# Feed-forward weight combinations (T1 to T4) moved from GpSimd to VectorE and interleaved with the split stream

A Trainium2 kernel in raw Bass, reviewed for correctness before it was run.

## The reference

~~~python
import math
import jax, jax.numpy as jnp
from jax import lax
import numpy as np
D_MODEL = 2048
BATCH = 1
SEQ = 512
DEPTH = 1
ATTN_HEADS = 8
ATTN_QK_DIM = 64
ATTN_V_DIM = 2 * ATTN_QK_DIM
ATTN_QK_WIDTH = ATTN_HEADS * 2 * ATTN_QK_DIM
ATTN_WIDTH = ATTN_HEADS * ATTN_V_DIM
Q_BLOCK = 128
MLSTM_HEADS = 4
MLSTM_QK_DIM = 128
MLSTM_V_DIM = 256
MLSTM_QK_WIDTH = MLSTM_HEADS * MLSTM_QK_DIM
MLSTM_WIDTH = MLSTM_HEADS * MLSTM_V_DIM
CONV_WIDTH = 4
CHUNK = 64
N_MEM = 256
CROSS_HEADS = 4
CROSS_HEAD_DIM = 128
CROSS_WIDTH = CROSS_HEADS * CROSS_HEAD_DIM
D_FF = 4 * D_MODEL
EPS = 1e-6
IN_WIDTHS = (ATTN_QK_WIDTH, ATTN_QK_WIDTH, ATTN_WIDTH, 2 * MLSTM_QK_WIDTH, MLSTM_WIDTH, MLSTM_WIDTH, MLSTM_HEADS, MLSTM_HEADS, D_MODEL, D_MODEL)
IN_WIDTH = sum(IN_WIDTHS)
kernel_name = "hybrid_diffattn_mlstm_gated_block"
def rms_norm(x, g):
    xf = x.astype(jnp.float32)
    y = xf * lax.rsqrt(jnp.mean(xf * xf, axis=-1, keepdims=True) + EPS)
    return (y * g.astype(jnp.float32)).astype(x.dtype)
def split_cols(z):
    idx, acc = [], 0
    for w in IN_WIDTHS[:-1]:
        acc += w
        idx.append(acc)
    return jnp.split(z, idx, axis=-1)
def causal_conv(u, w, b):
    c = u.shape[-1]
    out = lax.conv_general_dilated(u, w[:, None, :].astype(u.dtype), window_strides=(1,), padding=[(CONV_WIDTH - 1, 0)], dimension_numbers=('NWC', 'WIO', 'NWC'), feature_group_count=c)
    return out + b
def diff_attention(q, k, v, lam, slopes):
    b_, s_ = q.shape[:2]
    nb = s_ // Q_BLOCK
    scale = ATTN_QK_DIM ** -0.5
    q_blocks = q.reshape(b_, nb, Q_BLOCK, ATTN_HEADS, 2, ATTN_QK_DIM).swapaxes(0, 1)
    starts = jnp.arange(nb, dtype=jnp.int32) * Q_BLOCK
    k_pos = jnp.arange(s_, dtype=jnp.int32)
    v32 = v.astype(jnp.float32)
    def block(args):
        q_blk, start = args
        q_pos = start + jnp.arange(Q_BLOCK, dtype=jnp.int32)
        dist = q_pos[:, None] - k_pos[None, :]
        bias = -slopes[:, None, None] * dist.astype(jnp.float32)
        s = jnp.einsum('bqhmd,bkhmd->bhmqk', q_blk, k).astype(jnp.float32) * scale + bias[None, :, None]
        s = jnp.where(dist >= 0, s, -jnp.inf)
        p = jax.nn.softmax(s, axis=-1)
        w = p[:, :, 0] - lam * p[:, :, 1]
        return jnp.einsum('bhqk,bkhd->bqhd', w, v32)
    out = lax.map(block, (q_blocks, starts))
    return out.swapaxes(0, 1).reshape(b_, s_, ATTN_HEADS, ATTN_V_DIM)
def mlstm(q, k, v, i_pre, f_pre):
    b_, s_, h_, dk = q.shape
    dv = v.shape[-1]
    nc = s_ // CHUNK
    def chunks(t):
        return t.astype(jnp.float32).swapaxes(1, 2).reshape(b_, h_, nc, CHUNK, *t.shape[3:])
    q = chunks(q)
    k = chunks(k) * (dk ** -0.5)
    v = chunks(v)
    log_i = chunks(i_pre)
    log_f = jax.nn.log_sigmoid(chunks(f_pre))
    b = jnp.cumsum(log_f, axis=-1)
    g = b[..., -1]
    causal = jnp.tril(jnp.ones((CHUNK, CHUNK), dtype=bool))
    d = jnp.where(causal, b[..., :, None] - b[..., None, :] + log_i[..., None, :], -jnp.inf)
    a = g[..., None] - b + log_i
    m_loc = jnp.max(a, axis=-1)
    wa = jnp.exp(a - m_loc[..., None])
    c_loc = jnp.einsum('bhcsk,bhcsv->bhckv', wa[..., None] * k, v)
    n_loc = jnp.einsum('bhcs,bhcsk->bhck', wa, k)
    def step(carry, inp):
        c, n, m = carry
        c_l, n_l, m_l, g_c = inp
        m_new = jnp.maximum(g_c + m, m_l)
        a_old = jnp.exp(g_c + m - m_new)
        a_new = jnp.exp(m_l - m_new)
        c_new = a_old[..., None, None] * c + a_new[..., None, None] * c_l
        n_new = a_old[..., None] * n + a_new[..., None] * n_l
        return (c_new, n_new, m_new), (c, n, m)
    init = (jnp.zeros((b_, h_, dk, dv), jnp.float32), jnp.zeros((b_, h_, dk), jnp.float32), jnp.zeros((b_, h_), jnp.float32))
    xs = (jnp.moveaxis(c_loc, 2, 0), jnp.moveaxis(n_loc, 2, 0), jnp.moveaxis(m_loc, 2, 0), jnp.moveaxis(g, 2, 0))
    _, (c_prev, n_prev, m_prev) = lax.scan(step, init, xs)
    c_prev = jnp.moveaxis(c_prev, 0, 2)
    n_prev = jnp.moveaxis(n_prev, 0, 2)
    m_prev = jnp.moveaxis(m_prev, 0, 2)
    m_inter = b + m_prev[..., None]
    m_j = jnp.maximum(m_inter, jnp.max(d, axis=-1))
    w_inter = jnp.exp(m_inter - m_j)
    qk = jnp.einsum('bhcjd,bhcsd->bhcjs', q, k) * jnp.exp(d - m_j[..., None])
    num = w_inter[..., None] * jnp.einsum('bhcjk,bhckv->bhcjv', q, c_prev) + jnp.einsum('bhcjs,bhcsv->bhcjv', qk, v)
    den = w_inter * jnp.einsum('bhcjk,bhck->bhcj', q, n_prev) + jnp.sum(qk, axis=-1)
    h = num / jnp.maximum(jnp.abs(den), jnp.exp(-m_j))[..., None]
    return h.reshape(b_, h_, s_, dv).swapaxes(1, 2)
def setup_inputs(seed: int = 0) -> dict:
    key = jax.random.key(seed)
    ks = iter(jax.random.split(key, 40))
    f32 = jnp.float32
    def normal(shape, scale):
        return jax.random.normal(next(ks), shape, f32) * scale
    def gain(shape):
        return 1.0 + normal(shape, 0.02)
    L = DEPTH
    return {
        "x": normal((BATCH, SEQ, D_MODEL), 1.0),
        "mem": normal((BATCH, N_MEM, D_MODEL), 1.0),
        "norm_mix": gain((L, D_MODEL)),
        "w_in": normal((L, D_MODEL, IN_WIDTH), D_MODEL ** -0.5),
        "b_igate": normal((L, MLSTM_HEADS), 0.1),
        "b_fgate": jnp.broadcast_to(jnp.linspace(3.0, 6.0, MLSTM_HEADS, dtype=f32), (L, MLSTM_HEADS)) + normal((L, MLSTM_HEADS), 0.1),
        "conv_w": normal((L, CONV_WIDTH, 2 * MLSTM_QK_WIDTH), CONV_WIDTH ** -0.5),
        "conv_b": normal((L, 2 * MLSTM_QK_WIDTH), 0.02),
        "lam_q1": normal((L, ATTN_QK_DIM), 0.1),
        "lam_k1": normal((L, ATTN_QK_DIM), 0.1),
        "lam_q2": normal((L, ATTN_QK_DIM), 0.1),
        "lam_k2": normal((L, ATTN_QK_DIM), 0.1),
        "attn_norm": gain((L, ATTN_V_DIM)),
        "mlstm_norm": gain((L, MLSTM_WIDTH)),
        "w_attn_br": normal((L, ATTN_WIDTH, D_MODEL), ATTN_WIDTH ** -0.5),
        "w_mlstm_br": normal((L, MLSTM_WIDTH, D_MODEL), MLSTM_WIDTH ** -0.5),
        "w_out": normal((L, D_MODEL, D_MODEL), D_MODEL ** -0.5),
        "norm_cross": gain((L, D_MODEL)),
        "norm_mem": gain((L, D_MODEL)),
        "w_cq": normal((L, D_MODEL, CROSS_WIDTH), D_MODEL ** -0.5),
        "w_ckv": normal((L, D_MODEL, 2 * CROSS_WIDTH), D_MODEL ** -0.5),
        "w_co": normal((L, CROSS_WIDTH, D_MODEL), CROSS_WIDTH ** -0.5),
        "norm_mlp": gain((L, D_MODEL)),
        "w_up": normal((L, D_MODEL, D_FF), D_MODEL ** -0.5),
        "w_down": normal((L, D_FF, D_MODEL), D_FF ** -0.5),
        "norm_final": gain((D_MODEL,)),
    }
def reference(x, mem, norm_mix, w_in, b_igate, b_fgate, conv_w, conv_b, lam_q1, lam_k1, lam_q2, lam_k2, attn_norm, mlstm_norm, w_attn_br, w_mlstm_br, w_out, norm_cross, norm_mem, w_cq, w_ckv, w_co, norm_mlp, w_up, w_down, norm_final):
    b_, s_, _ = x.shape
    n_mem = mem.shape[1]
    slopes = jnp.exp2(-8.0 * jnp.arange(1, ATTN_HEADS + 1, dtype=jnp.float32) / ATTN_HEADS)
    for l in range(DEPTH):
        h = rms_norm(x, norm_mix[l])
        z = h @ w_in[l]
        aq, ak, av, mqk, mv, mo, mi, mf, ga, gm = split_cols(z)
        lam_init = 0.8 - 0.6 * math.exp(-0.3 * l)
        lam = (jnp.exp(jnp.dot(lam_q1[l], lam_k1[l]).astype(jnp.float32))
               - jnp.exp(jnp.dot(lam_q2[l], lam_k2[l]).astype(jnp.float32)) + lam_init)
        att = diff_attention(aq.reshape(b_, s_, ATTN_HEADS, 2, ATTN_QK_DIM),
                             ak.reshape(b_, s_, ATTN_HEADS, 2, ATTN_QK_DIM),
                             av.reshape(b_, s_, ATTN_HEADS, ATTN_V_DIM), lam, slopes)
        att = rms_norm(att, attn_norm[l]) * (1.0 - lam_init)
        att = att.reshape(b_, s_, ATTN_WIDTH).astype(x.dtype)
        mqk = jax.nn.silu(causal_conv(mqk, conv_w[l], conv_b[l]))
        mq, mk = jnp.split(mqk, 2, axis=-1)
        hm = mlstm(mq.reshape(b_, s_, MLSTM_HEADS, MLSTM_QK_DIM),
                   mk.reshape(b_, s_, MLSTM_HEADS, MLSTM_QK_DIM),
                   mv.reshape(b_, s_, MLSTM_HEADS, MLSTM_V_DIM),
                   mi + b_igate[l], mf + b_fgate[l])
        hm = rms_norm(hm, mlstm_norm[l].reshape(MLSTM_HEADS, MLSTM_V_DIM))
        hm = (hm.reshape(b_, s_, MLSTM_WIDTH) * jax.nn.sigmoid(mo.astype(jnp.float32))).astype(x.dtype)
        y = jax.nn.sigmoid(ga) * (att @ w_attn_br[l]) + jax.nn.sigmoid(gm) * (hm @ w_mlstm_br[l])
        x = x + y @ w_out[l]
        hc = rms_norm(x, norm_cross[l])
        mn = rms_norm(mem, norm_mem[l])
        cq = (hc @ w_cq[l]).reshape(b_, s_, CROSS_HEADS, CROSS_HEAD_DIM)
        ck, cv = jnp.split(mn @ w_ckv[l], 2, axis=-1)
        ck = ck.reshape(b_, n_mem, CROSS_HEADS, CROSS_HEAD_DIM)
        cv = cv.reshape(b_, n_mem, CROSS_HEADS, CROSS_HEAD_DIM)
        cs = jnp.einsum('bqhd,bkhd->bhqk', cq, ck).astype(jnp.float32) * (CROSS_HEAD_DIM ** -0.5)
        cp = jax.nn.softmax(cs, axis=-1)
        co = jnp.einsum('bhqk,bkhd->bqhd', cp, cv.astype(jnp.float32)).reshape(b_, s_, CROSS_WIDTH).astype(x.dtype)
        x = x + co @ w_co[l]
        hf = rms_norm(x, norm_mlp[l])
        x = x + jnp.square(jax.nn.relu(hf @ w_up[l])) @ w_down[l]
    return rms_norm(x, norm_final)
_drawn_inputs = setup_inputs
def setup_inputs(seed=0):
    import zlib
    import numpy as np
    out = dict(_drawn_inputs(seed))
    spreads = {}
    factors = {'norm_mix': 3.127,
     'b_igate': 64.0,
     'conv_b': 8.0,
     'lam_k1': 8.0,
     'lam_q2': 8.0,
     'attn_norm': 7.312,
     'mlstm_norm': 8.0,
     'norm_cross': 8.0,
     'norm_mem': 8.0,
     'norm_mlp': 9.848,
     'norm_final': 7.45}
    for name, (base, spread) in spreads.items():
        noise = np.random.default_rng([zlib.crc32(name.encode()), seed]).standard_normal(out[name].shape)
        drawn = base * np.exp(spread * noise) if base else spread * noise
        out[name] = __import__('jax').numpy.asarray(drawn.astype(out[name].dtype))
    for name, factor in factors.items():
        out[name] = (out[name] * factor).astype(out[name].dtype)
    return out
~~~

## The kernel before

This version passed the check below.

Parts that the change does not touch are left out, as marked.

~~~python
import math
from contextlib import ExitStack
import numpy as np
import concourse.bass as bass
from concourse import mybir
F32 = mybir.dt.float32
F32R = mybir.dt.float32r
ACT = mybir.ActivationFunctionType
ALU = mybir.AluOpType
AX = mybir.AxisListType.X
P = 128
SEQ = 512
D = 2048
NT = SEQ // P
KD = D // P
MEM = 256
MT = MEM // P
HEADS = 8
QK = 64
MH = 4
MV = 256
CH = 4
CONV = 4
D_FF = 4 * D
EPS = 1e-6
LAM_INIT = 0.8 - 0.6 * math.exp(-0.3 * 0)
BLK = 512
GR = 4
FF_CHUNK = 512
FF_ROUNDS = 7
BR_TILES = 8
MASKED = -1.0e30
C_Q, C_V, C_MQK, C_MV, C_MO = 0, 2048, 3072, 4096, 5120
C_IF, C_GATES = 6144, 6152
G_CKV, G_QK, G_V, G_GATE, G_MO, G_MQK, G_MV = 0, 8, 24, 32, 64, 72, 80
G_ABR, G_MBR, G_OUT, G_CQ, G_CO, G_FF = 88, 96, 104, 120, 124, 128
B_CKV, B_QK, B_V, B_GATE, B_MO, B_MQK, B_MV = 0, 2, 6, 8, 16, 18, 20
B_ABR, B_MBR, B_OUT, B_CQ, B_CO, B_FF = 22, 26, 30, 34, 35, 39
PRODUCTS = ("P1", "P2", "P6", "P7", "P5", "P4", "P3")
WITH_UP = ("P1", "U", "P2", "P6", "U", "P7", "P5", "U", "P4", "P3", "U")
LAND = {"P1": (0, 0), "P2": (0, 0), "P6": (1, 0), "P7": (1, 1), "P5": (1, 1), "P4": (1, 0), "P3": (0, 1)}
FRESH = ("P1", "P2", "P7")
LAST = ("P1", "P2", "P6", "P7", "P5", "Y", "P4", "Y", "P3", "Y", "Y")
C_LAST = 2 * FF_ROUNDS + 1
RING = 4
U_FIRST = 12
PER_ROUND = 44
def set_first(s):
    return U_FIRST + 11 * s
def set_units(s, last=False):
    return LAST if last and s == 1 else WITH_UP
def uses_before(blk, m):
# ... lines 53 to 62 left out
def hybrid_layer(nc, x, mem, norm_mix, w_in, b_igate, b_fgate, conv_w, conv_b, lam_q1, lam_k1, lam_q2, lam_k2,
# ... lines 64 to 66 left out
    KB = 1024
    NG = NT * MH
# ... lines 69 to 108 left out
    RAW = cursor[0]
    V_MIX, V_MEM, V_CROSS, V_MLP, V_TAP, V_CB, V_ATT, V_ML, N_VEC = 0, 16, 32, 48, 64, 96, 104, 105, 113
# ... lines 111 to 113 left out
    A = RAW + 64 * KB
# ... lines 115 to 122 left out
    R = A + 64 * KB
# ... lines 124 to 148 left out
    S = R2 + 32 * KB + 256
# ... lines 150 to 179 left out
    CK = S + 14 * KB
# ... lines 181 to 187 left out
    acc = [nc.alloc_psum_tensor(f"acc{m}", [P, BLK], F32) for m in range(4)]
    aux = [nc.alloc_psum_tensor(f"aux{m}", [P, BLK], F32) for m in range(4)]
    gates_dram = nc.dram_tensor("gates_scratch", [10, P, 4 * SEQ], F32).ap()
# ... lines 191 to 249 left out
    z_banks = (aux[0:2], aux[2:4], acc[0:2], acc[2:4])
    def quarter(s, name):
        slot, c = {"P1": (2, 0), "P5": (2, 0), "P7": (2, 1), "P2": (3, 0), "P4": (3, 0), "P3": (3, 1)}[name]
        return wide[slot][:, :, cols(c, BLK)]
    def four_back(s, pos, last=False):
        units = set_units(s, last)
        if pos >= 4:
# ... lines 257 to 270 left out
    def _(sp):
        def load(n, slot, src, turn=0, per=0):
            if n >= 4:
                sp.wait_ge(lo_ready, turn * per + (n - 3))
            sp.dma_start(raw[slot][:], src).then_inc(raw_loaded[slot], 16)
        for t in range(MT):
            sp.dma_start(mem_sb[:, t, :], mem_v[:, t, :]).then_inc(m_loaded[t], 16)
# ... lines 278 to 305 left out
        def gate_tile(k):
            if 2 <= k < KD + 2:
                sp.wait_ge(bank_free[(k - 2) % 4], freed(B_ABR + (k - 2) // 4, (k - 2) % 4))
            elif k >= KD + 2:
                sp.wait_ge(ys_ready, k - 1 - KD)
            sp.dma_start(gate_in[k % 2][:], gates_dram[k // 4, :, cols(k % 4, SEQ)]).then_inc(gate_loaded[k % 2], 16)
# ... lines 312 to 343 left out
        def load_up(slot, c, part, g):
            q = 2 * part + g
            sp.dma_start(raw[slot][:], w_up_v[:, GR * q:GR * q + GR, ds(c * FF_CHUNK, BLK)]).then_inc(raw_loaded[slot], 16)
        def load_down(slot, c, k, s):
            sp.dma_start(wide[slot][:], w_down_v[:, ds(c * 4 + 2 * k, 2), cols(s % 2, 2 * BLK)]).then_inc(raw_loaded[slot], 16)
        for slot in range(2):
            sp.wait_ge(lo_ready, G_FF - 3 + slot)
# ... lines 351 to 354 left out
        for slot in range(2):
            sp.wait_ge(unit_lo, 2 * slot + 2)
            load_up(slot, 1, 0, slot)
        def down_set(t, s, last=False):
            before, half = t * PER_ROUND + set_first(s - 1), s + 3
            sp.wait_ge(unit_lo, before + 7)
            load_down(2, 2 * t + s // 2, 0, s)
            sp.wait_ge(unit_lo, before + 9)
            if last and s == 1:
                load_down(0, C_LAST, 0, 0)
            else:
                load_up(0, 2 * t + half // 2, half % 2, 0)
            sp.wait_ge(unit_lo, before + 10)
            load_down(3, 2 * t + s // 2, 1, s)
            sp.wait_ge(unit_lo, before + 11)
            if last and s == 1:
                load_down(1, C_LAST, 1, 0)
            else:
                load_up(1, 2 * t + half // 2, half % 2, 1)
        for s in range(4):
            down_set(0, s)
        with sp.Fori(1, FF_ROUNDS) as t:
            for s in range(4):
                down_set(t, s)
        for s in range(2):
            down_set(FF_ROUNDS, s, last=True)
        first = FF_ROUNDS * PER_ROUND + set_first(1)
        sp.wait_ge(unit_lo, first + LAST.index("P5") + 1)
        load_down(2, C_LAST, 0, 1)
        sp.wait_ge(unit_used, first)
        sp.dma_start(gain_f[:], norm_final.partition_broadcast(P)).then_inc(fin_loaded, 16)
        sp.wait_ge(unit_lo, first + LAST.index("P3") + 1)
        load_down(3, C_LAST, 1, 1)
        for t in range(NT):
# ... lines 389 to 392 left out
        sp.wait_ge(out_stored, 2 * NT * 16)
    @block.gpsimd
    def _(pool):
        step = Steps(pool, pool_step)
        step(nc.gpsimd.memset(ident[:], 0.0))
        nc.gpsimd.affine_select(out=ident[:], in_=ident[:], compare_op=ALU.not_equal, fill=1.0, base=0,
                                pattern=[[-1, P]], channel_multiplier=1).then_inc(pool_const, 1)
        nc.gpsimd.memset(eps_att[:], P * EPS)
        nc.gpsimd.memset(eps_ml[:], MV * EPS)
        step(nc.gpsimd.memset(half_neg[:], -0.5))
        nc.gpsimd.memset(ones[:], 1.0).then_inc(pool_const, 1)
        step(nc.gpsimd.memset(tri[:], 1.0))
        nc.gpsimd.affine_select(out=tri[:], in_=tri[:], compare_op=ALU.is_ge, fill=0.0, base=0,
                                pattern=[[1, P]], channel_multiplier=-1).then_inc(pool_const, 1)
        step(nc.gpsimd.memset(above[:], 0.0))
        nc.gpsimd.affine_select(out=above[:], in_=above[:], compare_op=ALU.is_ge, fill=MASKED, base=0,
                                pattern=[[1, P]], channel_multiplier=-1).then_inc(pool_const, 1)
        inv = int(QK ** 0.5)
        step(nc.gpsimd.iota(alibi[:], pattern=[[inv, SEQ]], base=-inv * (SEQ - P), channel_multiplier=-inv,
                            allow_small_or_imprecise_dtypes=True))
        nc.gpsimd.affine_select(out=alibi[:], in_=alibi[:], compare_op=ALU.is_ge, fill=MASKED, base=SEQ - P,
                                pattern=[[-1, SEQ]], channel_multiplier=1).then_inc(pool_const, 1)
        def inv_rms(out_ap, var, sums, width, done):
            step(nc.gpsimd.tensor_scalar(var, sums, 1.0 / width, EPS, ALU.mult, ALU.add))
            nc.gpsimd.tensor_tensor(out_ap, var, half_neg[:, 0:var.shape[1]], ALU.pow).then_inc(done, 1)
        for t in range(MT):
            pool.wait_ge(mem_ss, t + 1)
            inv_rms(rs_mem[:, t:t + 1], var_mem[:, t:t + 1], ss_mem[:, t:t + 1], D, mem_rs)
        for t in range(NT):
            pool.wait_ge(x_ss, t + 1)
            inv_rms(rs_x[:, t:t + 1], var_x[:, t:t + 1], ss_x[:, t:t + 1], D, x_rs)
        def inv_rms_loop(turns, sums, eps, var, out_ap, ready, done):
            base = step.n
            with pool.Fori(0, turns) as i:
                step.turn = i
                pool.wait_ge(ready, i + 1)
                step(nc.gpsimd.tensor_tensor(var[:], sums[:], eps[:], ALU.add))
                nc.gpsimd.tensor_tensor(out_ap[:], var[:], half_neg[:, 0:1], ALU.pow).then_inc(done, 1)
            step.turn, step.n = 0, base + turns
        inv_rms_loop(HEADS * NT, o_ms, eps_att, o_var, o_rs, att_ms, att_rs)
        inv_rms_loop(NG, h_ms, eps_ml, h_var, h_rs, h_sq, h_rs_ok)
        pool.wait_ge(c_stat, 1)
        inv_rms(c_rs[:], c_var[:], c_sum[:], D, c_rs_ok)
        def mixed_weights(name, s, t, first, units):
            n = 4 * s + {"T1": 0, "T2": 1, "T3": 2, "T4": 3}[name]
            if name == "T1":
                pool.wait_ge(unit_lo, t * PER_ROUND + (first + 1))
                ins = nc.gpsimd.tensor_tensor(quarter(s, "P5"), quarter(s, "P7"), quarter(s, "P1"), ALU.subtract)
            elif name == "T2":
                pool.wait_ge(raw_loaded[3], t * 64 + (512 + 16 * (2 + s)))
                pool.wait_ge(mix_w_ready, t * 16 + n)
                ins = nc.gpsimd.tensor_tensor(t2[:], quarter(s, "P3"), quarter(s, "P5"), ALU.subtract)
            elif name == "T3":
                ins = nc.gpsimd.tensor_tensor(quarter(s, "P7"), quarter(s, "P3"), quarter(s, "P7"), ALU.subtract)
            else:
                pool.wait_ge(unit_lo, t * PER_ROUND + (first + units.index("P2") + 1))
                pool.wait_ge(mix_w_ready, t * 16 + n)
                ins = nc.gpsimd.tensor_tensor(quarter(s, "P4"), quarter(s, "P2"), t2[:], ALU.subtract)
            ins.then_inc(mix_w_ready, 1)
        def down_round(t, last=False):
            for s in range(2 if last else 4):
                for name in ("T1", "T2", "T3", "T4"):
                    mixed_weights(name, s, t, set_first(s), set_units(s, last))
        down_round(0)
        with pool.Fori(1, FF_ROUNDS) as t:
            down_round(t)
        down_round(FF_ROUNDS, last=True)
        for t in range(NT):
            pool.wait_ge(f_stat, t + 1)
            inv_rms(f_rs[:, t:t + 1], f_var[:, t:t + 1], f_sum[:, t:t + 1], D, f_rs_ok)
    @block.scalar
    def _(act):
        step = Steps(act, act_step)
        def split(n, turn=0, per=0):
            act.wait_ge(raw_loaded[n % 4], turn * (per * 4) + (n // 4 + 1) * 16)
            if n >= 2:
                act.wait_ge(granule_used, turn * per + (n - 1))
            nc.scalar.activation(whi[n % 2][:], raw[n % 4][:], ACT.Copy).then_inc(hi_ready, 1)
        def evac(blk, m, n_last, dst, src, turn=0, last_bank=3):
            wait_bank(act, blk, m, n_last, turn, last_bank=last_bank)
            nc.scalar.activation(dst, src, ACT.Copy).then_inc(bank_free[m], 1)
        def transposed_hi(k, full, bank, dst, gain, done):
            act.wait_ge(full, k + 1)
            nc.scalar.activation(dst, bank, ACT.Identity, scale=vec[:, gain + k:gain + k + 1]).then_inc(done, 1)
        def memory_squares(t):
            act.wait_ge(m_loaded[t], 16)
            nc.scalar.activation(mem_junk[t][:], mem_sb[:, t, :], ACT.Square, accum_out=ss_mem[:, t:t + 1]).then_inc(mem_ss, 1)
        def memory_hi(first):
            for k in range(first, first + 4):
                transposed_hi(k, memT_full, aux[k % 4][:, 0:MEM], memT_hi[:, k, :], V_MEM, memT_hi_ok)
        def x_squares(t):
            act.wait_ge(x_loaded[t], 16)
            nc.scalar.activation(x_junk[t][:], xs[:, t, :], ACT.Square, accum_out=ss_x[:, t:t + 1]).then_inc(x_ss, 1)
        memory_squares(0)
        act.wait_ge(vec_ready, 1)
        memory_hi(0)
        split(G_CKV)
        memory_hi(4)
        memory_squares(1)
        split(G_CKV + 1)
        memory_hi(8)
        x_squares(0)
        split(G_CKV + 2)
        memory_hi(12)
        x_squares(1)
        split(G_CKV + 3)
# ... lines 499 to 519 left out
        def plain_blocks(blk, n, count, dst):
            with act.Fori(0, count) as i:
                for g in range(4):
                    split(n + g + 1, i, 4)
# ... lines 524 to 526 left out
        plain_blocks(B_QK + 2, G_QK + 8, 2, lambda i, m: akT[:, ds(i * 4 + m, 1), :])
        score_operands_hi(0, first=True)
        plain_blocks(B_V, G_V, 2, lambda i, m: av[:, m, ds(i * BLK, BLK)])
        act.wait_ge(if_loaded, 48)
# ... lines 531 to 538 left out
        def attention_head(h, first=False, last=False):
            for g in range(NT):
# ... lines 541 to 560 left out
                if g == 3:
                    gate_evac(B_GATE, 2, G_GATE + 3, h)
                    gate_evac(B_GATE, 3, G_GATE + 3, h)
                    gate_store(B_GATE, h, 0)
        attention_head(0, first=True)
        with act.Fori(1, HEADS - 1) as h:
            attention_head(h)
        attention_head(HEADS - 1, last=True)
        act.wait_ge(if_full, 1)
        nc.scalar.activation(ifT[:], aux[0][0:4 * MH, :], ACT.Copy).then_inc(ifT_ready, 1)
# ... lines 571 to 692 left out
        def unit_split_hi(n, src, t=0):
            if n >= RING or not isinstance(t, int) or t:
                act.wait_ge(unit_used, t * PER_ROUND + (n - RING + 1))
            nc.scalar.activation(fhi[n % RING][:], src, ACT.Copy).then_inc(unit_hi, 1)
        def up_hi(n, slot, half, loads, t=0):
            act.wait_ge(raw_loaded[slot], t * 64 + (512 + 16 * loads))
            unit_split_hi(n, raw[slot][:, 2 * half:2 * half + 2, :], t)
        for j in range(4):
# ... lines 701 to 712 left out
        def hidden(c, n, t=0):
            if not isinstance(c, int) or c:
                act.wait_ge(side_lo, c * 7)
            for m in range(5):
                if m < 4:
                    if m < 3:
                        act.wait_ge(up_full, c * 3 + (m + 1))
                    else:
                        act.wait_ge(unit_used, t * PER_ROUND + (n + 1))
                    if m >= 2 or not isinstance(c, int) or c:
                        act.wait_ge(hid_ready, c * 4 + max(m - 1, 0))
# ... lines 724 to 727 left out
        def side_split_hi(name, c):
            if name == "P1":
                act.wait_ge(hid_ready, c * 4 + 4)
            elif name in ("P6", "P7", "P5", "P3"):
                act.wait_ge(sum_ready, c * 4 + {"P6": 2, "P7": 3, "P5": 1, "P3": 4}[name])
            src = s2[:] if name == "P6" else s1[:] if name == "P5" else side("P2" if name == "P3" else name)
            nc.scalar.activation(sides[name][0][:], src, ACT.Copy).then_inc(side_hi, 1)
# ... lines 735 to 747 left out
        def down_set(t, s, last=False):
            first, units, c = set_first(s), set_units(s, last), 2 * t + s // 2
            up = 0
            for pos, name in enumerate(units):
# ... lines 752 to 757 left out
                elif name == "Y":
                    act.wait_ge(raw_loaded[up % 2], t * 64 + (512 + 16 * (3 + s)))
                    unit_split_hi(n, wide[up % 2][:, :, cols(up // 2, BLK)], t)
                    up += 1
                elif name in ("P1", "P2", "P3"):
                    act.wait_ge(raw_loaded[2 if name == "P1" else 3], t * 64 + (512 + 16 * (2 + s)))
                    unit_split_hi(n, quarter(s, name), t)
                else:
                    act.wait_ge(mix_w_ready, t * 16 + (4 * s + {"P5": 1, "P6": 2, "P7": 3, "P4": 4}[name]))
                    unit_split_hi(n, t2[:] if name == "P6" else quarter(s, name), t)
                of, done = four_back(s, pos, last)
                if of % 2 and done != "U" and not (last and of > 0):
                    side_split_hi(done, 2 * t + (of + 1) // 2)
                if last and s == 1 and name == "P5":
                    for k in range(4):
                        act.wait_ge(hid_ready, c * 4 + (4 + k + 1))
                        nc.scalar.activation(plain_hi[:, k, :], hid[:, k, :], ACT.Copy).then_inc(side_hi, 1)
        def down_round(t, last=False):
            for s in range(2 if last else 4):
                down_set(t, s, last)
# ... lines 778 to 781 left out
        for z in range(4):
            act.wait_ge(raw_loaded[2 + z % 2], FF_ROUNDS * 64 + (512 + 16 * 4))
            unit_split_hi(set_first(2) + z, wide[2 + z % 2][:, :, cols(z // 2, BLK)], FF_ROUNDS)
        for m in range(NT):
# ... lines 786 to 800 left out
    def _(dve):
        step = Steps(dve, dve_step)
        def split(n, turn=0, per=0):
            dve.wait_ge(hi_ready, turn * per + (n + 1))
            nc.vector.tensor_tensor(wlo[n % 2][:], raw[n % 4][:], whi[n % 2][:].bitcast(F32), ALU.subtract).then_inc(lo_ready, 1)
        def transposed_lo(k, hi_ok, bank, dst, hi, gain, done):
            dve.wait_ge(hi_ok, k + 1)
            nc.vector.scalar_tensor_tensor(out=dst, in0=bank, scalar=vec[:, gain + k:gain + k + 1], in1=hi.bitcast(F32),
                                           op0=ALU.mult, op1=ALU.subtract).then_inc(done, 1)
        dve.wait_ge(vec_full, 1)
        nc.vector.tensor_copy(vec[:, 0:N_VEC], aux[3][:, 0:N_VEC]).then_inc(vec_ready, 1)
# ... lines 812 to 872 left out
        nc.vector.tensor_tensor(wif_parts[:, :, 2 * MH:4 * MH], wif_raw[:], wif_parts[:, :, 0:2 * MH].bitcast(F32),
                                ALU.subtract).then_inc(wif_lo_ok, 1)
        dve.wait_ge(pool_const, 5)
        base = step.n
# ... lines 877 to 932 left out
        def gates_b():
            dve.wait_ge(soft_ready, 1)
            nc.vector.scalar_tensor_tensor(out=by_tile(col["logf"]), in0=gif[:, :, MH:2 * MH], scalar=0.0,
                                           in1=by_tile(col["ln_f"]), op0=ALU.min, op1=ALU.subtract).then_inc(logf_ready, 1)
        def gates_c():
            dve.wait_ge(cum_full, 1)
            step(nc.vector.tensor_copy(col["b"][:], aux[1][:, 0:NG]))
            step(nc.vector.tensor_copy(col["total"][:], aux[1][:, NG:2 * NG]))
            nc.vector.tensor_tensor(by_tile(col["u"]), gif[:, :, 0:MH], by_tile(col["b"]), ALU.subtract).then_inc(u_ready, 1)
        def gates_d():
            dve.wait_ge(uT_full, 1)
# ... lines 944 to 972 left out
        for g in range(4):
            split(G_MO + 5 + g)
            for k in (2 * g, 2 * g + 1):
                dve.wait_ge(att_hi, k + 1)
                nc.vector.tensor_tensor(br_lo[:, k, :], aqT[:, k, :], br_hi[:, k, :].bitcast(F32), ALU.subtract).then_inc(att_lo, 1)
        def silu(k):
            e = sig_e[k % 2]
# ... lines 980 to 1056 left out
        def output_lo(k):
            dve.wait_ge(hm_hi, k + 1)
            nc.vector.tensor_tensor(br_lo[:, k, :], hmT[:, k, :], br_hi[:, k, :].bitcast(F32), ALU.subtract).then_inc(hm_lo, 1)
        def output_gate(half):
            part = moT[:, 4 * half:4 * half + 4, :]
# ... lines 1062 to 1095 left out
        for j in range(4):
            for g in range(2):
                split(G_MBR + 2 * j + g + 1)
            for m in range(4):
# ... lines 1100 to 1107 left out
                nc.vector.tensor_tensor(act_lo[:, k, :], ysum[k % 2][:], act_hi[:, k, :].bitcast(F32),
                                        ALU.subtract).then_inc(y_lo, 1)
        def query_input_lo(k):
            transposed_lo(k, x1T_hi, aux[k % 4][:], act_lo[:, k, :], act_hi[:, k, :], V_CROSS, x1T_lo)
# ... lines 1112 to 1152 left out
        def cross_output_lo(h):
            dve.wait_ge(co_hi, h + 1)
            nc.vector.tensor_tensor(coT_lo[:, h, :], acc[2 + h % 2][:], coT_hi[:, h, :].bitcast(F32), ALU.subtract).then_inc(co_lo, 1)
        cross_max(0)
        cross_normalize(0)
# ... lines 1158 to 1170 left out
        def unit_split_lo(n, src, t=0):
            dve.wait_ge(unit_hi, t * PER_ROUND + (n + 1))
            nc.vector.tensor_tensor(flo[n % RING][:], src, fhi[n % RING][:].bitcast(F32), ALU.subtract).then_inc(unit_lo, 1)
        def up_lo(n, slot, half, t=0):
            unit_split_lo(n, raw[slot][:, 2 * half:2 * half + 2, :], t)
        for j in range(4):
            if j < 3:
                split(G_CO + j + 1)
            else:
                up_lo(0, 0, 0)
                up_lo(1, 0, 1)
            for m in range(4):
                if j:
                    mlp_input_lo(4 * (j - 1) + m)
                wait_bank(dve, B_CO + j, m, G_CO + j)
                nc.vector.tensor_tensor(xs[:, m, cols(j, BLK)], acc[m][:], xs[:, m, cols(j, BLK)], ALU.add).then_inc(bank_free[m], 1)
        def mlp_scale():
            dve.wait_ge(x2_sq, 16)
            step(nc.vector.reduce_sum(m_sum[:], x_sums[:], AX))
            step(nc.vector.tensor_scalar(m_var[:], m_sum[:], 1.0 / D, EPS, ALU.mult, ALU.add))
            step(nc.vector.reciprocal(m_inv[:], m_var[:]))
        def side_sum(name, c):
            n = c * 4 + {"S1": 0, "S2": 1, "S3": 2, "S4": 3}[name]
            if name == "S1":
                dve.wait_ge(hid_ready, c * 4 + 4)
                if not isinstance(c, int) or c:
                    dve.wait_ge(side_lo, c * 7)
                ins = nc.vector.tensor_tensor(s1[:], side("P7"), side("P4"), ALU.add)
            else:
                dve.wait_ge(sum_ready, n)
                if name == "S2":
                    ins = nc.vector.tensor_tensor(s2[:], s1[:], side("P1"), ALU.subtract)
                elif name == "S3":
                    ins = nc.vector.tensor_tensor(side("P7"), side("P1"), side("P7"), ALU.subtract)
                else:
                    dve.wait_ge(side_lo, c * 7 + 2)
                    ins = nc.vector.tensor_tensor(side("P2"), side("P2"), s2[:], ALU.subtract)
            ins.then_inc(sum_ready, 1)
        def side_split_lo(name, c):
            dve.wait_ge(side_hi, c * 7 + (PRODUCTS.index(name) + 1))
            src = s2[:] if name == "P6" else s1[:] if name == "P5" else side("P2" if name == "P3" else name)
            nc.vector.tensor_tensor(sides[name][1][:], src, sides[name][0][:].bitcast(F32), ALU.subtract).then_inc(side_lo, 1)
        def land(name, n, s, t):
            half, side_ = LAND[name]
            k = 7 * s + PRODUCTS.index(name)
            dve.wait_ge(unit_used, t * PER_ROUND + (n + 1))
            dve.wait_ge(pair_free, t * 28 + (k + 2))
            for i, bank in enumerate(bank_pair(s, name)):
                m, j = 2 * half + i, 2 * (s % 2) + side_
                ins = nc.vector.scalar_tensor_tensor(out=xs[:, m, cols(j, BLK)], in0=bank[:], scalar=m_inv[:, m:m + 1],
                                                     in1=xs[:, m, cols(j, BLK)], op0=ALU.mult, op1=ALU.add)
            ins.then_inc(pair_free, 1)
        up_lo(2, 1, 0)
        up_lo(3, 1, 1)
        for k in range(12, KD):
            mlp_input_lo(k)
        mlp_scale()
        nc.vector.memset(turn_mark[:], 0.0).then_inc(pair_free, 1)
        nc.vector.memset(prob_scale[:], 0.0).then_inc(pair_free, 1)
        for n in range(4, 8):
            up_lo(n, 2 + (n - 4) // 2, n % 2)
        for n in range(8, 12):
            up_lo(n, (n - 8) // 2, n % 2)
        side_sum("S1", 0)
        side_split_lo("P1", 0)
        side_sum("S2", 0)
        side_sum("S3", 0)
        side_split_lo("P2", 0)
        side_sum("S4", 0)
        side_split_lo("P6", 0)
        side_split_lo("P7", 0)
        def down_set(t, s, first_round=False):
            first, units, c = set_first(s), set_units(s), 2 * t + s // 2
            up = 0
            for pos, name in enumerate(units):
                n = first + pos
                of, done = four_back(s, pos)
                if done != "U" and not (first_round and of < 0):
                    land(done, n - 4, of, t)
                if name == "U":
                    up_lo(n, up // 2, up % 2, t)
                    up += 1
                else:
                    unit_split_lo(n, t2[:] if name == "P6" else quarter(s, name), t)
                if s % 2 == 0:
                    if pos == 0:
                        side_split_lo("P5", c)
                    if pos == 2:
                        side_split_lo("P4", c)
                    if pos == 3:
                        side_split_lo("P3", c)
                else:
                    if pos == 5:
                        side_split_lo("P1", c + 1)
                        side_sum("S1", c + 1)
                        side_sum("S2", c + 1)
                    if pos == 6:
                        side_sum("S3", c + 1)
                    if pos == 7:
                        side_split_lo("P2", c + 1)
                    if pos == 8:
                        side_sum("S4", c + 1)
                        side_split_lo("P6", c + 1)
                    if pos == 10:
                        side_split_lo("P7", c + 1)
        def down_round(t, first_round=False):
            for s in range(4):
                down_set(t, s, first_round)
        def land_plain(half):
            dve.wait_ge(pair_free, landed + LAND_BEFORE[half])
            for m in range(NT):
                if m < 3:
                    dve.wait_ge(up_full, (C_LAST + 1 + half) * 3 + m + 1)
                else:
                    dve.wait_ge(unit_used, first + (7, 10)[half] + 1)
                nc.vector.scalar_tensor_tensor(out=xs[:, m, cols(half, BLK)], in0=acc[m][:], scalar=m_inv[:, m:m + 1],
                                               in1=xs[:, m, cols(half, BLK)], op0=ALU.mult, op1=ALU.add).then_inc(y_landed, 1)
        down_round(0, first_round=True)
        with dve.Fori(1, FF_ROUNDS) as t:
            down_round(t)
        down_set(FF_ROUNDS, 0)
        first = FF_ROUNDS * PER_ROUND + set_first(1)
        landed = 2 + 28 * FF_ROUNDS
        LAND_BEFORE = (7 + 6, 7 + 7)
        LANDS = {"P2": ("P4",), "P6": ("P3",), "P5": ("P1", "P2"), "P4": ("P7",), "P3": (), "Y0": ("P6",), "Y1": ("P5",), "Y2": ("P4",)}
        up = 0
        for pos, name in enumerate(LAST):
            n = set_first(1) + pos
            for done in LANDS.get(f"Y{up}" if name == "Y" else name, ()):
                if pos < 3:
                    land(done, set_first(0) + WITH_UP.index(done), 0, FF_ROUNDS)
                else:
                    land(done, set_first(1) + LAST.index(done), 1, FF_ROUNDS)
            if name == "Y":
                if up == 0:
                    for k in range(4):
                        dve.wait_ge(side_hi, C_LAST * 7 + k + 1)
                        nc.vector.tensor_tensor(plain_lo[:, k, :], hid[:, k, :], plain_hi[:, k, :].bitcast(F32), ALU.subtract).then_inc(side_lo, 1)
                unit_split_lo(n, wide[up % 2][:, :, cols(up // 2, BLK)], FF_ROUNDS)
                up += 1
            else:
                unit_split_lo(n, t2[:] if name == "P6" else quarter(1, name), FF_ROUNDS)
        land_plain(0)
        for z in range(4):
            unit_split_lo(set_first(2) + z, wide[2 + z % 2][:, :, cols(z // 2, BLK)], FF_ROUNDS)
            if z == 0:
                land("P3", set_first(1) + LAST.index("P3"), 1, FF_ROUNDS)
        land_plain(1)
        def left_gain(m):
            if m == 0:
                dve.wait_ge(fin_loaded, 16)
            dve.wait_ge(x3_sq, m + 1)
            nc.vector.tensor_tensor(xs[:, m, 0:D // 2], xs[:, m, 0:D // 2], gain_f[:, 0:D // 2], ALU.mult).then_inc(left_ready, 1)
        def right_scale(m):
            dve.wait_ge(f_rs_ok, m + 1)
            nc.vector.scalar_tensor_tensor(out=xs[:, m, D // 2:D], in0=xs[:, m, D // 2:D], scalar=f_rs[:, m:m + 1],
                                           in1=gain_f[:, D // 2:D], op0=ALU.mult, op1=ALU.mult).then_inc(out_right, 1)
        for m in range(NT):
            dve.wait_ge(z_full, m + 1)
            for j in range(2):
                nc.vector.scalar_tensor_tensor(out=xs[:, m, cols(2 + j, BLK)], in0=z_banks[m][j][:], scalar=m_inv[:, m:m + 1],
                                               in1=xs[:, m, cols(2 + j, BLK)], op0=ALU.mult, op1=ALU.add).then_inc(z_landed, 1)
            if m == 0:
                left_gain(0)
            if m < NT - 1:
                left_gain(m + 1)
            dve.wait_ge(x3_sq, NT + 2 * m + 2)
            nc.vector.reduce_sum(f_sum[:, m:m + 1], x_sums[:, m, 0:3], AX).then_inc(f_stat, 1)
            if m:
                right_scale(m - 1)
        right_scale(NT - 1)
    @block.tensor
    def _(pe):
        def product(blk, n, granules, operands, turn=0, blk_per=1, n_per=0, banks=4, width=BLK, hooks=None, inputs=None,
                    tile_input=None):
            hooks = hooks or {}
            for g in range(granules):
# ... lines 1348 to 1354 left out
                for m in range(banks):
# ... lines 1356 to 1366 left out
                    if m == banks - 1:
                        ins.then_inc(granule_used, 1)
                    elif g == granules - 1:
                        ins.then_inc(bank_full, 1)
                    for piece in hooks.get((g, m + 1), ()):
# ... lines 1372 to 1394 left out
        def memory_scales():
# ... lines 1396 to 1398 left out
            pe.wait_ge(memT_lo_ok, KD - 3)
            nc.tensor.matmul(aux[0][:, 0:MEM], ones[:], rs_diag[:], start=True, stop=True).then_inc(rs_row_full, 1)
        for k in range(8):
            memory_tile(k)()
# ... lines 1403 to 1422 left out
        mixer = (act_hi, act_lo)
        with pe.Fori(0, 4) as i:
            product(B_QK, G_QK, 4, features(*mixer), turn=i, n_per=4)
        pe.wait_ge(lam_val, 1)
        nc.tensor.matmul(aux[0][:, 0:1], ones[0:1, :], lam_s[0:1, 1:2], start=True, stop=True).then_inc(lam_full, 1)
        with pe.Fori(0, 2) as i:
            product(B_V, G_V, 4, tokens(*mixer), turn=i, n_per=4)
        def head_pieces(h):
            def scores(g):
                def piece():
# ... lines 1433 to 1435 left out
                    for mp in range(2):
                        half = slice(mp * QK, (mp + 1) * QK)
                        nc.tensor.matmul(aux[mp][:, 0:n], q_map[:, mp, cols(g)], k_map[:, mp, 0:n], start=True, stop=False)
                        ins = nc.tensor.matmul(aux[mp][:, 0:n], q_map[half, mp, cols(g)], k_lo[half, 0:n],
                                               start=False, stop=True)
# ... lines 1441 to 1483 left out
        def cumulate():
            pe.wait_ge(logf_ready, 1)
            pe.wait_ge(pool_const, 3)
            nc.tensor.matmul(aux[1][:, 0:NG], tri[:], gate_col["logf"][:], start=True, stop=True)
            nc.tensor.matmul(aux[1][:, NG:2 * NG], ones[:], gate_col["logf"][:], start=True, stop=True).then_inc(cum_full, 1)
        def u_transpose():
            pe.wait_ge(u_ready, 1)
# ... lines 1491 to 1512 left out
        def unit_outer(u):
            c, h = divmod(u, MH)
            def piece():
# ... lines 1516 to 1521 left out
                pe.wait_ge(w_ready, u + 1)
                nc.tensor.matmul(aux[2][:, 0:MV + 1], ew[:], vaug[:, c, h, :], start=True, stop=True).then_inc(n_full, 1)
                if c == NT - 1:
                    return
                if u:
                    pe.wait_ge(hm_ready, 2 * u)
                nc.tensor.matmul(aux[3][:, 0:MV + 1], kw[:], vaug[:, c, h, :], start=True, stop=True).then_inc(c_full, 1)
            return piece
        def unit_transposes(u):
# ... lines 1531 to 1587 left out
        for h in range(CH):
# ... lines 1589 to 1599 left out
            pe.wait_ge(cT_dve, h + 1)
            nc.tensor.matmul(acc[2 + h % 2][:], cv[:, 1, cols(h)], probT[1][:], start=False, stop=True).then_inc(co_full, 1)
        def x2_tile(k):
            return residual_transposes(k, B_CO, x2T_full, x2T_hi, x2T_lo)
# ... lines 1604 to 1612 left out
        def up_unit(n, u, c, t=0, hooks=None):
            pe.wait_ge(unit_lo, t * PER_ROUND + (n + 1))
            s = n % RING
            for m in range(4):
# ... lines 1617 to 1634 left out
        def down_unit(name, n, s, c, t):
            pe.wait_ge(unit_lo, t * PER_ROUND + (n + 1))
            if s % 2 == 0:
                pe.wait_ge(side_lo, c * 7 + (PRODUCTS.index(name) + 1))
            pe.wait_ge(pair_free, t * 28 + (7 * s + PRODUCTS.index(name) + 1))
            a_hi, a_lo = sides[name]
            r = n % RING
# ... lines 1642 to 1650 left out
        def plain_unit(n, y, t):
            pe.wait_ge(unit_lo, t * PER_ROUND + (n + 1))
            half, g = y // 2, y % 2
            pe.wait_ge(side_lo, C_LAST * 7 + 2 * g + 2)
# ... lines 1655 to 1693 left out
        for m in range(NT):
# ... lines 1695 to 1698 left out
            for z in range(4):
                half, g = z // 2, z % 2
                n = set_first(2) + z
                if m == 0:
                    pe.wait_ge(unit_lo, FF_ROUNDS * PER_ROUND + n + 1)
                r, bank = n % RING, z_banks[m][half]
                for i in range(2):
# ... lines 1706 to 1711 left out
_INS = ["x", "mem", "norm_mix", "w_in", "b_igate", "b_fgate", "conv_w", "conv_b", "lam_q1", "lam_k1", "lam_q2", "lam_k2",
        "attn_norm", "mlstm_norm", "w_attn_br", "w_mlstm_br", "w_out", "norm_cross", "norm_mem", "w_cq", "w_ckv", "w_co",
        "norm_mlp", "w_up", "w_down", "norm_final"]
def kernel(**inputs):
# ... lines 1716 to 1719 left out
    for name in _INS:
        a = np.ascontiguousarray(inputs[name])
        arrays[f"in_{name}"] = a
        args.append(nc.dram_tensor(f"in_{name}", a.shape, mybir.dt.from_np(a.dtype), kind="ExternalInput").ap())
    args.append(nc.dram_tensor("out_0", (1, SEQ, D), F32, kind="ExternalOutput").ap())
# ... lines 1725 to 1728 left out
~~~

## The change

The feed-forward phase forms mixed down-projection weights with four subtractions per set, T1 to T4. They ran as a separate stream on GpSimd and now run on VectorE, which handles two-input elementwise work faster. Each subtraction is placed before the unit that consumes it, in both the looped `down_set` and the unrolled last set. The `mix_w_ready` counts and the waits inside `mixed_weights` are kept, so ScalarE needs no change.

~~~diff
--- before.py
+++ after.py
@@ -432,32 +432,8 @@
         inv_rms_loop(HEADS * NT, o_ms, eps_att, o_var, o_rs, att_ms, att_rs)
         inv_rms_loop(NG, h_ms, eps_ml, h_var, h_rs, h_sq, h_rs_ok)
         pool.wait_ge(c_stat, 1)
         inv_rms(c_rs[:], c_var[:], c_sum[:], D, c_rs_ok)
-        def mixed_weights(name, s, t, first, units):
-            n = 4 * s + {"T1": 0, "T2": 1, "T3": 2, "T4": 3}[name]
-            if name == "T1":
-                pool.wait_ge(unit_lo, t * PER_ROUND + (first + 1))
-                ins = nc.gpsimd.tensor_tensor(quarter(s, "P5"), quarter(s, "P7"), quarter(s, "P1"), ALU.subtract)
-            elif name == "T2":
-                pool.wait_ge(raw_loaded[3], t * 64 + (512 + 16 * (2 + s)))
-                pool.wait_ge(mix_w_ready, t * 16 + n)
-                ins = nc.gpsimd.tensor_tensor(t2[:], quarter(s, "P3"), quarter(s, "P5"), ALU.subtract)
-            elif name == "T3":
-                ins = nc.gpsimd.tensor_tensor(quarter(s, "P7"), quarter(s, "P3"), quarter(s, "P7"), ALU.subtract)
-            else:
-                pool.wait_ge(unit_lo, t * PER_ROUND + (first + units.index("P2") + 1))
-                pool.wait_ge(mix_w_ready, t * 16 + n)
-                ins = nc.gpsimd.tensor_tensor(quarter(s, "P4"), quarter(s, "P2"), t2[:], ALU.subtract)
-            ins.then_inc(mix_w_ready, 1)
-        def down_round(t, last=False):
-            for s in range(2 if last else 4):
-                for name in ("T1", "T2", "T3", "T4"):
-                    mixed_weights(name, s, t, set_first(s), set_units(s, last))
-        down_round(0)
-        with pool.Fori(1, FF_ROUNDS) as t:
-            down_round(t)
-        down_round(FF_ROUNDS, last=True)
         for t in range(NT):
             pool.wait_ge(f_stat, t + 1)
             inv_rms(f_rs[:, t:t + 1], f_var[:, t:t + 1], f_sum[:, t:t + 1], D, f_rs_ok)
     @block.scalar
@@ -1209,8 +1185,24 @@
         def side_split_lo(name, c):
             dve.wait_ge(side_hi, c * 7 + (PRODUCTS.index(name) + 1))
             src = s2[:] if name == "P6" else s1[:] if name == "P5" else side("P2" if name == "P3" else name)
             nc.vector.tensor_tensor(sides[name][1][:], src, sides[name][0][:].bitcast(F32), ALU.subtract).then_inc(side_lo, 1)
+        def mixed_weights(name, s, t, first, units):
+            n = 4 * s + {"T1": 0, "T2": 1, "T3": 2, "T4": 3}[name]
+            if name == "T1":
+                dve.wait_ge(unit_lo, t * PER_ROUND + (first + 1))
+                ins = nc.vector.tensor_tensor(quarter(s, "P5"), quarter(s, "P7"), quarter(s, "P1"), ALU.subtract)
+            elif name == "T2":
+                dve.wait_ge(raw_loaded[3], t * 64 + (512 + 16 * (2 + s)))
+                dve.wait_ge(mix_w_ready, t * 16 + n)
+                ins = nc.vector.tensor_tensor(t2[:], quarter(s, "P3"), quarter(s, "P5"), ALU.subtract)
+            elif name == "T3":
+                ins = nc.vector.tensor_tensor(quarter(s, "P7"), quarter(s, "P3"), quarter(s, "P7"), ALU.subtract)
+            else:
+                dve.wait_ge(unit_lo, t * PER_ROUND + (first + units.index("P2") + 1))
+                dve.wait_ge(mix_w_ready, t * 16 + n)
+                ins = nc.vector.tensor_tensor(quarter(s, "P4"), quarter(s, "P2"), t2[:], ALU.subtract)
+            ins.then_inc(mix_w_ready, 1)
         def land(name, n, s, t):
             half, side_ = LAND[name]
             k = 7 * s + PRODUCTS.index(name)
             dve.wait_ge(unit_used, t * PER_ROUND + (n + 1))
@@ -1246,8 +1238,16 @@
                 n = first + pos
                 of, done = four_back(s, pos)
                 if done != "U" and not (first_round and of < 0):
                     land(done, n - 4, of, t)
+                if pos == 1:
+                    mixed_weights("T1", s, t, first, units)
+                if pos == 2:
+                    mixed_weights("T2", s, t, first, units)
+                if pos == 3:
+                    mixed_weights("T3", s, t, first, units)
+                if pos == 4:
+                    mixed_weights("T4", s, t, first, units)
                 if name == "U":
                     up_lo(n, up // 2, up % 2, t)
                     up += 1
                 else:
@@ -1293,15 +1293,18 @@
         landed = 2 + 28 * FF_ROUNDS
         LAND_BEFORE = (7 + 6, 7 + 7)
         LANDS = {"P2": ("P4",), "P6": ("P3",), "P5": ("P1", "P2"), "P4": ("P7",), "P3": (), "Y0": ("P6",), "Y1": ("P5",), "Y2": ("P4",)}
         up = 0
+        T_BEFORE = {"P2": "T1", "P6": "T2", "P7": "T3", "P5": "T4"}
         for pos, name in enumerate(LAST):
             n = set_first(1) + pos
             for done in LANDS.get(f"Y{up}" if name == "Y" else name, ()):
                 if pos < 3:
                     land(done, set_first(0) + WITH_UP.index(done), 0, FF_ROUNDS)
                 else:
                     land(done, set_first(1) + LAST.index(done), 1, FF_ROUNDS)
+            if name in T_BEFORE:
+                mixed_weights(T_BEFORE[name], 1, FF_ROUNDS, first, LAST)
             if name == "Y":
                 if up == 0:
                     for k in range(4):
                         dve.wait_ge(side_hi, C_LAST * 7 + k + 1)
~~~

## The check

The check is the build for the chip, then a run in the instruction-level simulator with its race detector on. The run must end, and the outputs must be finite and agree with the reference within bounds. The ways it can end:

A. it passes
B. a data race: two accesses to the same memory (SBUF, PSUM or DRAM) that nothing orders, a PSUM bank conflict among them
C. a semaphore race: a wait that different increments can meet, or an increment or clear that is not ordered with a wait and can change what the wait sees
D. deadlock or hang: instructions wait on each other for ever, whether the build finds the cycle, the simulator stops, or the run times out
E. NaN or inf turns up in an output or on the way
F. wrong values: finite, but they differ from the reference by more than the check allows
G. a read of memory that was never written or still holds another tile's data, or an access out of bounds
H. the build refuses the kernel: no space, an operand or instruction that the hardware rules do not allow, or a check of the builder such as low-precision accumulation
I. the chip stops the program with an error

## The review, before the run

**Regular sets (rounds 0 to 6, and set 0 of round 7).** `down_set` passes its local `first = set_first(s)`, which is relative to the round. `mixed_weights` adds `t * PER_ROUND` itself.
- T1 is issued at position 1 and waits for `unit_lo >= t*44 + first + 1`. VectorE's own split of P1 at position 0 makes that increment, so the wait is met.
- T4 at position 4 waits for `first + 2 + 1`, and P2 was split at position 2. Safe.
- T2 waits for `raw_loaded[3]` at the value ScalarE already needs for P2, so it adds no new dependency cycle.

**Overwrites in place.**
- T1 writes P5 over P1. ScalarE's read of P1 precedes `unit_hi`, VectorE's split waits on that, and T1 waits on the split's `unit_lo`.
- T4 writes P4 over P2 by the same chain.
- T3 overwrites P7 after T2 has waited for T1 through `mix_w_ready`.
- `t2` is rewritten in the next set only after T1's `unit_lo` wait, which covers the P6 split that read it.

**Same-engine read after write.** The Trainium skill's VectorE page says program order alone does not make this safe. T2 and T4 wait on `mix_w_ready`. The splits of P6, P7, P5 and P4 wait on `unit_hi`, which ScalarE raises only after its own `mix_w_ready` wait. Safe.

**Order of production against ScalarE.** ScalarE needs counts 2, 3, 1 and 4 for P6 (position 3), P7 (5), P5 (6) and P4 (8). T1 to T4 come at positions 1 to 4, always before VectorE blocks on the matching `unit_hi`. There is no cycle here. `mix_w_ready` still rises by 16 per round.

**DMA reuse.** Slot 2 is reloaded after `before + 7` and slot 3 after `before + 10`. Both come after every T that touches the slot. Safe.

**GpSimd remainder.** Only the `f_stat` loop is left after `c_rs`. It uses none of the removed state.

**Operands.** The operands are the same SBUF tiles that VectorE already subtracts in `unit_split_lo`. No PSUM is involved and the arithmetic is unchanged.

**Last set (round 7, set 1).** This place deserves the least trust. The enclosing scope defines

`first = FF_ROUNDS * PER_ROUND + set_first(1)`

which is 7·44 + 23 = 331, an absolute unit number. `land_plain` uses it that way, with no round term added. The new call is

`mixed_weights(T_BEFORE[name], 1, FF_ROUNDS, first, LAST)`

Inside, T1 executes `dve.wait_ge(unit_lo, t * PER_ROUND + (first + 1))` with t = 7. That is 308 + 332 = 640, so the round offset is added twice.

The available increments of `unit_lo` are:
- 12 initial units.
- 7·44 = 308 in the full rounds.
- 11 for set 0 of round 7.
- 11 for set 1.
- 4 for the trailing z units.

The final total is 346. When T1 is reached at `LAST` position 1, only P1 of this set has been split, so the count is 332. That is the value the wait should have asked for.

`unit_lo` is raised by VectorE's own `unit_split_lo`, and VectorE is the engine now waiting. Nothing else shown raises it, and 640 exceeds the whole kernel's total. T4 would ask for 308 + 331 + 1 + 1 = 641, equally out of reach. The old GpSimd code called `set_first(s)` with `s = 1`, giving 308 + 24 = 332, so it did not have this problem.

With VectorE stopped, ScalarE blocks on `mix_w_ready` for P6, TensorE on `unit_lo` for the next unit, and SP on its `unit_lo` waits. GpSimd blocks on `f_stat`. No output is stored.

Nothing earlier in the changed code looks like a race, and the loops should run through round 6 and set 0 of round 7 first.

Chances: A 2%, B 1%, C 1%, D 94%, E 0%, F 1%, G 0%, H 1%, I 0%.

Forecast: D

## The result

The version deadlocked.

~~~text
DeadlockException: Deadlock detected!
simulate(): machine quiescent with 15 timeline(s) still parked — deadlock:
  core 0 I-1015: parked on SemWait { wait: SyncWait { sync_type: semaphore, id: 232, ant_name: Some("f_stat"), wait_mode: sem_ge_imm, wait_value: Some(1), wait_reg: None }, receive_overhead_ns: 35 }
  core 0 I-1017: parked on DeviceAcquire { device: Engine { engine: Pool, component: WAIT_STAGE }, role: OTHER, parts: DeviceParts { mask: 65535, mode: 0 } }
  core 0 I-1019: parked on DeviceAcquire { device: Engine { engine: Pool, component: WAIT_STAGE }, role: OTHER, parts: DeviceParts { mask: 65535, mode: 0 } }
  core 0 I-1021: parked on DeviceAcquire { device: Engine { engine: Pool, component: WAIT_STAGE }, role: OTHER, parts: DeviceParts { mask: 65535, mode: 0 } }
  core 0 I-1023: parked on DeviceAcquire { device: Engine { engine: Pool, component: WAIT_STAGE }, role: OTHER, parts: DeviceParts { mask: 65535, mode: 0 } }
  core 0 I-1025: parked on DeviceAcquire { device: Engine { engine: Pool, component: WAIT_STAGE }, role: OTHER, parts: DeviceParts { mask: 65535, mode: 0 } }
  core 0 I-1027: parked on DeviceAcquire { device: Engine { engine: Pool, component: WAIT_STAGE }, role: OTHER, parts: DeviceParts { mask: 65535, mode: 0 } }
  core 0 I-1029: parked on DeviceAcquire { device: Engine { engine: Pool, component: WAIT_STAGE }, role: OTHER, parts: DeviceParts { mask: 65535, mode: 0 } }
  core 0 I-12501: parked on SemWait { wait: SyncWait { sync_type: semaphore, id: 241, ant_name: Some("unit_lo"), wait_mode: sem_ge_imm, wait_value: Some(333), wait_reg: None }, receive_overhead_ns: 12 }
  core 0 I-12801: parked on DeviceAcquire { device: Engine { engine: Pool, component: WAIT_STAGE }, role: OTHER, parts: DeviceParts { mask: 65535, mode: 0 } }
  core 0 I-2936: parked on SemWait { wait: SyncWait { sync_type: semaphore, id: 249, ant_name: Some("mix_w_ready"), wait_mode: sem_ge_imm, wait_value: Some(118), wait_reg: None }, receive_overhead_ns: 4 }
  core 0 I-5488: parked on SemWait { wait: SyncWait { sync_type: semaphore, id: 241, ant_name: Some("unit_lo"), wait_mode: sem_ge_imm, wait_value: Some(640), wait_reg: None }, receive_overhead_ns: 7 }
  core 0 I-5490: parked on DeviceAcquire { device: Engine { engine: DVE, component: WAIT_STAGE }, role: OTHER, parts: DeviceParts { mask: 65535, mode: 0 } }
  core 0 I-5492: parked on DeviceAcquire { device: Engine { engine: DVE, component: WAIT_STAGE }, role: OTHER, parts: DeviceParts { mask: 65535, mode: 0 } }
[cut]
~~~

## The repair

A later version passed the same check. Against the failing version:

~~~diff
--- before.py
+++ after.py
@@ -1297,19 +1297,19 @@
         T_BEFORE = {"P2": "T1", "P6": "T2", "P7": "T3", "P5": "T4"}
         for pos, name in enumerate(LAST):
             n = set_first(1) + pos
             for done in LANDS.get(f"Y{up}" if name == "Y" else name, ()):
                 if pos < 3:
                     land(done, set_first(0) + WITH_UP.index(done), 0, FF_ROUNDS)
                 else:
                     land(done, set_first(1) + LAST.index(done), 1, FF_ROUNDS)
             if name in T_BEFORE:
-                mixed_weights(T_BEFORE[name], 1, FF_ROUNDS, first, LAST)
+                mixed_weights(T_BEFORE[name], 1, FF_ROUNDS, set_first(1), LAST)
             if name == "Y":
                 if up == 0:
                     for k in range(4):
                         dve.wait_ge(side_hi, C_LAST * 7 + k + 1)
                         nc.vector.tensor_tensor(plain_lo[:, k, :], hid[:, k, :], plain_hi[:, k, :].bitcast(F32), ALU.subtract).then_inc(side_lo, 1)
                 unit_split_lo(n, wide[up % 2][:, :, cols(up // 2, BLK)], FF_ROUNDS)
                 up += 1
             else:
                 unit_split_lo(n, t2[:] if name == "P6" else quarter(1, name), FF_ROUNDS)
~~~

## Why

**The fault.** The last feed-forward set on VectorE runs in straight-line code. There `first` is the variable of the enclosing scope:

`first = FF_ROUNDS * PER_ROUND + set_first(1)`

This is an absolute unit number: 7·44 + (12 + 11) = 331. The new call passes it on:

`mixed_weights(T_BEFORE[name], 1, FF_ROUNDS, first, LAST)`

`mixed_weights` expects a number relative to the round, because it adds the round itself:

`dve.wait_ge(unit_lo, t * PER_ROUND + (first + 1))`

With t = 7 the wait asks for 308 + 332 = 640. The tool prints that value for I-5488: `unit_lo` with `wait_value: Some(640)`.

**Why 640 never comes.** `unit_lo` is raised by `unit_split_lo` on VectorE. Over the whole kernel that makes 12 + 7·44 + 11 + 11 + 4 = 346 increments. In code order, the T1 wait stands at position 1 of `LAST`, just before the split of P2. Behind it, on the same engine, stand that split and all the later ones. VectorE is therefore both the waiter and the only engine that the printed code shows raising the count. Even the later splits would not bring it to 640.

**The other parked engines.** P1 of this set is split at position 0, which brings `unit_lo` to 332.
- I-12501 waits for 333. That is TensorE's wait for P2, unit 24: 308 + 24 + 1.
- I-2936 waits for `mix_w_ready` at 118. That is ScalarE's wait for P6 in this set: 112 + 4 + 2. The count is 112 + 4 = 116, since T1 to T4 of set 0 are done and T1 of set 1 is stuck.
- I-1015 waits for `f_stat` at 1. That is the GpSimd tail, which follows VectorE's final reductions.
- The `WAIT_STAGE` entries are instructions queued behind the waits on Pool and DVE.

By the code, SP should next stand at 331 + 4 + 1 = 336. Its entry does not appear in the printed part of the list, which is cut.

**The repair.** One argument changes: `first` becomes `set_first(1)`, which is 23. T1 then asks for 308 + 24 = 332, which the split of P1 at position 0 supplies. T4 asks for 308 + 23 + 1 + 1 = 333, which the split of P2 at position 1 supplies before T4 is reached at position 4. T2 and T3 do not use `first` at all. This cures the fault and does not merely silence the check: each wait again names the split whose source T1 or T4 overwrites.

**What had no part in it.** The move from GpSimd to VectorE, the placement at positions 1 to 4 of `down_set`, the `T_BEFORE` table and the counts of `mix_w_ready` are all unchanged in the version that passed. The local `first = set_first(s)` in `down_set` was already relative, so the rounds and set 0 of round 7 were not affected.

**What is not settled.** The evidence does not show whether T1 and T4 still need their `unit_lo` waits now that they run on the engine that raises the count. No version without them was run.

## On a chip

A chip would very probably hang here too, because the code never raises `unit_lo` to 640 and VectorE would wait without end. The Trainium skill's page "Debugging Trainium Hangs" names unsatisfiable semaphore waits among the usual causes of a kernel hang. No chip run is shown.

## The review in hindsight

The review was right in letter and cause. The deciding step was to ask which `first` the last call passes. It found the enclosing definition, computed 331, put it into the wait inside `mixed_weights` and got 640, the value the tool printed.

It then closed the remaining way out by counting every increment of `unit_lo`, 346 in all, and by noting that the stopped engine is the one that raises it. It also predicted the right waits for ScalarE (P6 on `mix_w_ready`), TensorE (the next unit) and GpSimd (`f_stat`), and the run shows all three.

Its clearance of the regular sets agrees with the run, which got as far as set 1 of round 7, and with the repair, which left those lines alone. Its statement about SP fits the code, but the printed part of the log does not show it. No real flaw stands out.

## What to carry to other kernels

When a helper that takes a loop-relative base is called from straight-line code, check which variable of that name is in scope and whether it already holds the round offset. Put real numbers into each wait and compare them with the total increments the semaphore can ever receive. When work moves onto an engine that alone raises a semaphore the work waits on, every such wait must be met by increments that come earlier in that engine's own order. Peeled last trips need this count separately, because the looped copies can be correct.
